# A change to a kernel

A Trainium2 kernel in raw Bass. Each change is traced through the code before it is run; then its result is given, and at the end why.

## The inputs

From the reference program:

~~~python
D_MODEL = 1024
BATCH = 1
SEQ = 256
DEPTH = 1
N_HEADS = 8
QK_NOPE_DIM = 64
QK_ROPE_DIM = 32
V_HEAD_DIM = 64
Q_LORA_RANK = 256
KV_LORA_RANK = 256
ROPE_THETA = 10000.0
ATTN_WIDTH = N_HEADS * V_HEAD_DIM
Q_BLOCK = 128
FOURIER_GROUPS = 8
FOURIER_GROUP_DIM = 64
FOURIER_WIDTH = FOURIER_GROUPS * FOURIER_GROUP_DIM
N_BRANCHES = 2
N_EXPERT_GROUPS = 4
EXPERTS_PER_GROUP = 8
N_EXPERTS = N_EXPERT_GROUPS * EXPERTS_PER_GROUP
TOP_K_INNER = 2
D_EXPERT = 256
N_ADA = 6
EPS = 1e-6
IN_SIZES = (Q_LORA_RANK, KV_LORA_RANK, QK_ROPE_DIM, FOURIER_WIDTH, N_BRANCHES * D_MODEL)
IN_SPLITS = tuple(int(v) for v in np.cumsum(IN_SIZES)[:-1])
IN_COLS = int(sum(IN_SIZES))
DEPTH_2 = 2
GRID_W = 64
CTX_LEN = 256
HEAD_DIM = 64
NA_HEADS = D_MODEL // 2 // HEAD_DIM
NA_WIN_ROWS = 8
NA_WIN_COLS = 16
DIFF_HEAD_DIM = 64
DIFF_V_DIM = 2 * DIFF_HEAD_DIM
DIFF_HEADS = D_MODEL // 2 // DIFF_V_DIM
NA_WIDTH = NA_HEADS * HEAD_DIM
DIFF_QK_WIDTH = DIFF_HEADS * 2 * DIFF_HEAD_DIM
N_MOD = 9
def setup_inputs(seed=0):
    out = dict(first_inputs(seed))
    for name, value in second_inputs(seed + 1).items():
        if name != "x":
            out[name + "_2"] = value
    return out
def setup_inputs(seed=0):
    import zlib
    import numpy as np
    out = dict(_drawn_inputs(seed))
    spreads = {}
    factors = {'g_norm_mix': 8.0,
     'g_q_lat': 8.0,
     'g_kv_lat': 8.0,
     'b_gates': 8.0,
     'g_norm_ffn': 2.821,
     'b_router_group': 6.133,
     'b_router_expert': 8.0,
     'na_rpb_2': 6.134}
    for name, (base, spread) in spreads.items():
        noise = np.random.default_rng([zlib.crc32(name.encode()), seed]).standard_normal(out[name].shape)
        drawn = base * np.exp(spread * noise) if base else spread * noise
        out[name] = __import__('jax').numpy.asarray(drawn.astype(out[name].dtype))
    for name, factor in factors.items():
        out[name] = (out[name] * factor).astype(out[name].dtype)
    return out
~~~

## The kernel

This version passes the check below. Parts that the changes do not touch are left out, as marked.

~~~python
import concourse.bass as bass
from concourse import mybir
from contextlib import ExitStack
import numpy as np
P = 128
D = 1024
KD = D // P
S = 256
TB = S // P
EPS = 1e-6
H1, NOPE, ROPE, VD = 8, 64, 32, 64
QKD = NOPE + ROPE
LORA = 256
KL = LORA // P
NG, NE8 = 4, 8
NEXP = NG * NE8
# ... lines 17 to 19 left out
NA_H, DF_H, HD = 8, 4, 64
# ... lines 21 to 24 left out
PAGE = 2048
SLOTS = 3
UNIT_PAGES = 3
# ... lines 28 to 37 left out
PAGE_AT, _n = {}, 0
# ... lines 39 to 43 left out
    PAGE_AT[_name] = _n
    _n += _c
NPAGES = _n
G_AT = (7, 8, 9, 10, 11, 12, 13, 14)
UP_AT = {"uq": 4, "uk": 5, "uv": 6}
BR_AT = 15
# ... lines 50 to 65 left out
MOE_PAGES = NEXP * UNIT_PAGES
GSLOTS = S // P + NG - 1
NUNIT = NEXP
JOBS = [(_u, _j) for _u in range(NE8) for _j in range(2)] + [(_u, 1 + _u // NE8) for _u in range(NE8, NUNIT)]
NJOB = len(JOBS)
DONE_AT = {_u: _t for _t, (_u, _j) in enumerate(JOBS)}
MOD_JOBS = list(range(1, 16)) + list(range(17, 37, 2))
assert len(MOD_JOBS) == MOD_AT["ctx_ff"] - MOD_AT["moe"]
assert MOD_AT["ctx_ff"] + 6 == (MOD0 + 40) // 2 and 2 * MOD_AT["ff11"] >= MOD1 + 64
def build(nc, pages, mpages, acts, vecs, mbias, small):
    f32, f32r, bf16, i32 = mybir.dt.float32, mybir.dt.float32r, mybir.dt.bfloat16, mybir.dt.int32
    ALU, ACT, AX = mybir.AluOpType, mybir.ActivationFunctionType, mybir.AxisListType
    ctx = ExitStack()
    with ctx:
        def sb(name, shape, dt=f32):
            return ctx.enter_context(nc.sbuf_tensor(name, shape, dt))
        sems = {}
        def sem(name):
            if name not in sems:
# ... lines 85 to 90 stand in the diff
        MACC = sb("MACC", [P, 2, 2, FU])
        HT = sb("HT", [P, KD, S])
# ... lines 93 to 98 stand in the diff
        YCH, YCL = YC2[:, 0], YC2[:, 1]
        with nc.sbuf_tensor("XRR", [P, KD * S], f32r) as XRR:
            pass
        XR = sb("XR", [P, KD, S])
        RT = sb("RT", [P, 2 * S])
# ... lines 104 to 111 left out
        SIL = sb("SIL", [P, 2, S])
        MSK = sb("MSK", [P, S])
# ... lines 114 to 117 left out
        WRT = sb("WRT", [P, KD, NG + NEXP])
        BRT = sb("BRT", [P, NG + NEXP])
        REV = sb("REV", [P, NE8])
# ... lines 121 to 133 left out
        with nc.sbuf_tensor("RR", [P, 11008], f32r) as RR:
# ... lines 135 to 161 left out
        YT = reg(4096, TB, D)
        RW = reg(8192, 8, 80)
        LGT = reg(2048, S, parts=NG + NEXP)
        EM = [reg(8832, TB, P), reg(3840, TB, P)]
# ... lines 166 to 168 left out
        CWS = reg(10624, GSLOTS, NE8)
        IOTA, TRI, PIDX = reg(9088, P), reg(9088 + P, P), reg(9088 + 2 * P, 1)
        GI = RW[:, 7, 64:64 + NG].bitcast(i32)
        OH, CW8 = RW[:, 3, 0:TB * NG].rearrange("p (t g) -> p t g", t=TB), RW[:, 3, 16:32].rearrange("p (t e) -> p t e", t=TB)
        HID = MSK[:].rearrange("p (j n) -> p j n", j=2)
        HTT = WRT[:].rearrange("p k n -> p (k n)")[:, 0:2 * P].rearrange("p (j n) -> p j n", j=2)
        XRf = XR[:].rearrange("p k t -> p (k t)")
        PAIRH = [W6[:, 0:2, :], W6[:, 4:6, :]]
        PAIRL = [W6[:, 2:4, :].rearrange("p a (k n) -> p a k n", k=KD), YC2]
        XG = [tuple(x[:, 4 * a:4 * a + 4, :].rearrange("p k (h n) -> p (k h) n", h=2) for x in (YH, YL)) for a in range(2)]
        XG.append(tuple(RR[:, a * D:(a + 1) * D].rearrange("p (k n) -> p k n", k=KD) for a in range(2)))
# ... lines 180 to 204 stand in the diff
        KA = reg(1024, 4, 2 * S)
        VA = reg(3072, NKT, 512)
        P2 = reg(5120, 2, 2, 512)
# ... lines 208 to 226 left out
        PS = [ctx.enter_context(nc.psum_tensor(f"bank{b}", [P, 512], f32)) for b in range(8)]
        ACC, GU, MODB, MISC = (0, 1, 2, 3), (4, 5), 6, 7
        TURN = 4
# ... lines 230 to 236 left out
        def down_low(u):
            low = XRR if u % 2 else RR[:, 6144:6144 + PAGE]
            return [low[:, j * D:(j + 1) * D] for j in range(2)]
        def out_banks(j):
            return (5, 6) if j == 1 else (0, 1)
# ... lines 242 to 247 left out
        slot = [sem(f"page_in_{i}") for i in range(SLOTS)]
# ... lines 249 to 254 left out
        s_tile = sem("tile_done")
        s_fa = sem("act_read_tile")
# ... lines 257 to 261 left out
        s_mhi, s_mlo = sem("expert_page_hi"), sem("expert_page_lo")
        s_gu, s_gsil, s_ghid, s_gturn, s_ght, s_gdown = (sem("expert_gate_up"), sem("expert_silu"), sem("expert_hid"),
                                                         sem("expert_turned"), sem("expert_hid_copied"), sem("expert_down"))
        s_os, s_osl, s_sct, s_scd = (sem("group_out_high"), sem("group_out_low"), sem("group_scattered"),
                                     sem("group_added"))
        s_em, s_gat, s_xh, s_xl, s_aux, s_auxd = (sem("group_onehot"), sem("group_gathered"), sem("group_hi"), sem("group_lo"),
# ... lines 268 to 278 left out
        def tile(name, n, banks, reader, page=None, own=None, free=None):
# ... lines 280 to 296 left out
        PA = {name: at - (MOE_PAGES if at > PAGE_AT["moe"] else 0) for name, at in PAGE_AT.items()}
        RPAGES = NPAGES - MOE_PAGES
# ... lines 299 to 314 left out
        def key(h):
# ... lines 316 to 336 left out
        for half in range(2):
            for kind in range(2):
                for q in (2 * half, 2 * half + 1):
                    tile(f"br{'af'[kind]}{q}", 1, ((2, 3), (4, 5))[kind][q % 2:q % 2 + 1], "dve",
                         page=BR_AT + 2 * half + kind if q % 2 else None)
# ... lines 342 to 411 left out
        prev_free, last = {}, {}
        for key in order:
# ... lines 414 to 425 left out
        OPERANDS = {"y": (YH, YL), "yc": (YCH, YCL)}
# ... lines 427 to 484 left out
        def _(sp):
            def page(p, i=0):
                if p >= SLOTS:
                    sp.wait_ge(s_lo, i * 2 * UNIT_PAGES + (p + 1 - SLOTS))
                src = MIX_ORDER[p] if p in MIX_ORDER and isinstance(i, int) else \
                    MID_ORDER[p] if p in MID_ORDER and isinstance(i, int) else \
                    i * 2 * UNIT_PAGES + p + (MOE_PAGES if p >= PA["ctx_ff"] else 0)
                sp.dma_start(raw[:, p % SLOTS, :], pages[src]).then_inc(slot[p % SLOTS], 16)
            def mod_page(m, i=0):
                if m >= MSLOTS:
                    sp.wait_ge(s_macc, i * 2 + (m + 1 - MSLOTS))
                sp.dma_start(mraw[:, m % MSLOTS, :], mpages[mod_at(m) if isinstance(i, int) else i * 2 + m]).then_inc(mslot[m % MSLOTS], 16)
            for m in range(MOD_AT["gates"]):
                sp.dma_start(FIRST[m], mpages[m].rearrange("p (k n) -> p k n", k=KD)).then_inc(sem(f"first_in_{m}"), 16)
# ... lines 499 to 501 left out
            for p in range(1, PA["moe"]):
                if p == SLOTS - 1:
                    mod_page(8)
                    sp.wait_ge(sem("first_rows"), len(FIRST))
                    sp.dma_start(WKR, small["wkr"]).then_inc(sem("in_small"), 16)
                    sp.dma_start(ROTA, small["rota"]).then_inc(sem("in_small"), 16)
                page(p)
                if p == SLOTS - 1:
                    for dst, src in ((IDENT[:], small["ident"]),
# ... lines 511 to 514 left out
                        sp.dma_start(dst, src).then_inc(sem("in_small"), 16)
                    sp.dma_start(MB[:, 16:NMOD, :], mbias[:, 16:NMOD, :]).then_inc(sem("in_mb_rest"), 16)
# ... lines 517 to 520 left out
            sp.wait_ge(sem("group_known"), 1)
            def group_page(j):
                return nc.values_load(GI[0:1, j:j + 1], engines=[mybir.EngineType.SP], min_val=PAGE_AT["moe"],
                                      max_val=PAGE_AT["moe"] + (NG - 1) * NE8 * UNIT_PAGES,
                                      skip_runtime_bounds_check_because="the group's number is held to the last one on the chip")
            first = [group_page(0)]
# ... lines 527 to 549 stand in the diff
                    for p in range(PA["proj_a"], PA["ff01"]):
                        page(p)
                        if p in behind:
                            mod_page(MOD_AT["mixer"] + behind[p])
                    mod_page(MOD_AT["mixer"] + 4)
                elif name == "cin":
                    for p in range(PA["cin"], PA["ff11"]):
                        page(p)
                        for m in {0: (0,), 4: (1,), 6: (2,), 8: (3,), 10: (4,), 12: (5,)}.get(p - PA["cin"], ()):
# ... lines 559 to 565 stand in the diff
                    units(sp, PASSES[name][5], unit)
        @block.gpsimd
        def _(pool):
            def rest(p, i=0):
                pool.wait_ge(s_hi, i * SLOTS + (p + 1))
                nc.gpsimd.tensor_tensor(WL[:, p % SLOTS, :], raw[:, p % SLOTS, :], WH[:, p % SLOTS, :].bitcast(f32),
                                        ALU.subtract).then_inc(s_lo, 1)
            chain = [0]
            def link(ins):
                chain[0] += 1
                ins.then_inc(sem("pool_chain"), 1)
                pool.wait_ge(sem("pool_chain"), chain[0])
            p_ = nc.gpsimd
# ... lines 579 to 600 left out
            p_.tensor_scalar(ANG, ANG, PI, -PI, ALU.min, ALU.max).then_inc(sem("ang"), 1)
# ... lines 602 to 607 left out
            for half in range(2):
                cols = slice(half * PAGE // 2, (half + 1) * PAGE // 2)
                pool.wait_ge(*((sem("start_half_high"), 1), (s_hi, 1))[half])
                last = p_.tensor_tensor(WL[:, 0, cols], raw[:, 0, cols], WH[:, 0, cols].bitcast(f32), ALU.subtract)
            last.then_inc(s_lo, 1)
            rest(1)
            ring(2, PA["ctx_ff"] - 2)
# ... lines 615 to 647 stand in the diff
                norm_low_page(n)
                at = behind
            ring(at, RPAGES - at)
        @block.tensor
        def _(pe):
# ... lines 653 to 661 left out
            def arrived(p, i=0):
                pe.wait_ge(s_lo, i * 2 * UNIT_PAGES + (p + 1))
# ... lines 664 to 686 left out
            def norm_groups(n):
                ps = opened(pe, f"ss{n}")
                pe.wait_ge(s_sq, NCH * (n + 1))
                for k in range(KD):
                    rows = slice(GW * (k % NG4), GW * (k % NG4 + 1))
                    last = mm(ps[rows, 0:S], ONES[:, 0:GW], XR[:, k, :], start=(k < NG4), stop=(k >= KD - NG4),
                              skip_group_check=True)
# ... lines 694 to 705 left out
            def tile_page(ps, x, w, high, low):
                for k in range(KD):
# ... lines 708 to 713 left out
                    for h in range(2):
                        last = mm(ps[:, h * S:(h + 1) * S], w(0, k, h), x[1][:, k, :], start=False, stop=(k == KD - 1),
                                  skip_group_check=True)
# ... lines 717 to 792 left out
            def first_rows(m):
                pe.wait_ge(sem(f"first_in_{m}"), 16)
                for k in range(KD):
                    rows = slice(GW * (k % NG4), GW * (k % NG4 + 1))
# ... lines 797 to 799 left out
            def first_turn(m):
                pe.wait_ge(sem("first_copied"), m + 1)
                for b in range(2):
                    c = S + 2 * m + b
                    last = mm(PS[MODB][:, c:c + 1], ROWS[m % 4][:, b * P:(b + 1) * P], ONE_OF, start=True, stop=True,
                              skip_group_check=True)
# ... lines 806 to 1003 left out
            GATE_UP, SPARE = (2, 3), 5
            def logits():
                ps = opened(pe, "rt")
                for k in range(KD):
                    pe.wait_ge(s_yf, KD + k + 1)
                    last = mm(ps[0:NG + NEXP, 0:S], WRT[:, k, :], XS[:, k, :], start=(k == 0), stop=(k == KD - 1),
                              skip_group_check=True)
# ... lines 1011 to 1031 left out
            def gather(j, r):
                ps = PS[gather_bank(j, r)]
                if r == 0:
                    pe.wait_ge(s_em, j + 1)
                    if j == 2:
# ... lines 1037 to 1052 stand in the diff
                elif j == 0:
                    pe.wait_ge(sem("comb"), 1)
                for t in range(TB):
                    nc.tensor.transpose(ps[:, t * P:(t + 1) * P], EM[j % 2][:, t, :], IDENT[:])
                for t in range(TB):
                    last = mm(ps[:, S:S + NE8], EM[j % 2][:, t, :], CW8[:, t, :], start=(t == 0), stop=(t == TB - 1),
                              skip_group_check=True)
                last.then_inc(s_aux, 1)
            def to_tokens(ps, slots, r):
                for b in range(2):
                    k = 2 * r + b
                    for j in slots:
                        for part in OS[j]:
                            last = mm(ps[:, b * S:(b + 1) * S], part[:, k * P:(k + 1) * P], ET[:, j % 3, :],
                                      start=(j == slots[0] and part is OS[j][0]), stop=(j == slots[-1] and part is OS[j][1]),
                                      skip_group_check=True)
                return last
            def scatter(g, r):
# ... lines 1071 to 1075 left out
                    pe.wait_ge(s_scd, 4 * g + r)
                to_tokens(PS[SPARE], slots, r).then_inc(s_sct, 1)
            def last_scatter():
                for r in range(4):
# ... lines 1080 to 1086 stand in the diff
                hi = PAIRH[u % 2].rearrange("p a (k n) -> p k a n", k=KD)
                lo = PAIRL[u % 2].rearrange("p a k n -> p k a n")
                if half == 0:
                    pe.wait_ge(s_mhi, 2 * (u + 1))
                    if t > 1:
                        pe.wait_ge(s_ghid, t - 1)
                    if u % NE8 == 0:
                        pe.wait_ge(s_xl, 2 * (j + 1))
                for k in range(6) if half == 0 else range(6, KD):
                    mm(out, x[0][:, k, :], hi[:, k, :, :], start=(k == 0), stop=False, skip_group_check=True)
                    mm(out, x[1][:, k, :], hi[:, k, :, :], start=False, stop=False, skip_group_check=True)
                if half == 0:
                    return
# ... lines 1100 to 1111 stand in the diff
                if part == 0:
                    pe.wait_ge(s_xl, 1)
                pe.wait_ge(sem("expert_first_half_low"), part + 1)
                hi = PAIRH[0][:, part, :].rearrange("p (k n) -> p k n", k=KD)
                lo = PAIRL[0][:, part]
                for k in range(KD):
                    if k == KD // 2:
                        if part == 0:
                            pe.wait_ge(s_xl, 2)
                        pe.wait_ge(*low_done(0, part))
                    last = mm3x(ps[:, part * S:(part + 1) * S], [a[:, k, :] for a in x], [w[:, k, :] for w in (hi, lo)],
                                k == 0, k == KD - 1)
                if part:
                    last.then_inc(s_gu, 1)
            def turn_hid(t):
                pe.wait_ge(s_ghid, t + 1)
                pe.wait_ge(s_ght, t)
                if t == 0:
# ... lines 1130 to 1136 stand in the diff
                u, slot_j = JOBS[t]
                pe.wait_ge(s_ght, t + 1)
                pe.wait_ge(sem(f"expert_down_in_{u % 2}"), 16 * (u // 2 + 1))
                if u % NE8 == 0:
                    if slot_j == 1:
                        pe.wait_ge(s_xl, 6)
                    if slot_j > 1:
                        pe.wait_ge(s_osl, 2 if slot_j == 2 else 2 * slot_j)
                if u in SPLIT_DOWN:
# ... lines 1146 to 1148 left out
                    for j in range(2):
                        for n in range(2):
                            o, cols = PS[out_banks(slot_j)[n]][:, :], slice(n * 512, (n + 1) * 512)
                            mm(o, HTH[:, j, :], wh[j][:, cols], start=False, stop=False, skip_group_check=True)
                            mm(o, HTL[:, j, :], wh[j][:, cols], start=False, stop=False, skip_group_check=True)
                            last = mm(o, HTH[:, j, :], wl[j][:, cols], start=False, stop=(u % NE8 == NE8 - 1 and j == 1),
                                      skip_group_check=True)
# ... lines 1156 to 1161 stand in the diff
                                  start=(u % NE8 == 0 and j == 0), stop=(u % NE8 == NE8 - 1 and j == 1), skip_group_check=True)
                last.then_inc(s_gdown, 1)
            logits()
# ... lines 1165 to 1176 left out
            for t in range(NJOB):
# ... lines 1178 to 1200 left out
                if t == NJOB - 4:
                    pe.wait_ge(s_macc, MOD_AT["ctx_ff"])
# ... lines 1203 to 1242 left out
            for a in range(NA_N + 3):
                if a < NA_N:
# ... lines 1245 to 1250 left out
                    for side in range(2):
                        rows = slice(HD * side, HD * (side + 1))
# ... lines 1253 to 1391 left out
        def _(act):
            f = nc.scalar.activation
            chain = [0]
            def link(ins):
                chain[0] += 1
                ins.then_inc(s_ac, 1)
                act.wait_ge(s_ac, chain[0])
# ... lines 1399 to 1449 left out
            at, cap = [0], [PA["ctx_ff"] - 1]
            def after(p):
                while at[0] <= min(p + SLOTS, cap[0]):
                    split(at[0])
                    at[0] += 1
# ... lines 1455 to 1553 left out
            def copy1(h):
                ps = filled(act, f"pt{h}")
                f(PT1[:, h % 2, :, :], ps[:, :].rearrange("p (a t) -> p a t", a=2), ACT.Copy).then_inc(sem("pt1"), 1)
# ... lines 1557 to 1570 left out
            def expert_split(u, part):
                act.wait_ge(*expert_in(u, part))
                if u > 1:
                    act.wait_ge(s_gu, DONE_AT[u - 2] + 1)
                f(PAIRH[u % 2][:, part, :], expert_raw(u, part), ACT.Copy).then_inc(s_mhi, 1)
# ... lines 1576 to 1586 stand in the diff
                act.wait_ge(sem(f"expert_down_in_{u % 2}"), 16 * (u // 2 + 1))
                if u > 2:
                    act.wait_ge(s_gdown, DONE_AT[u - 2] + 1)
                for j in range(2):
                    last = f(down_high(u)[j], down_page(u)[:, j * D:(j + 1) * D], ACT.Copy)
                last.then_inc(sem("expert_down_high"), 1)
            def out_copy(j):
                act.wait_ge(s_gdown, 15 if j == 0 else NE8 * (j + 1))
                if j > 1:
                    act.wait_ge(s_sct, 4 * (j - 1))
                for n in range(2):
                    f(OS[j][0][:, n * 512:(n + 1) * 512], PS[out_banks(j)[n]][:, :], ACT.Copy).then_inc(s_os, 1)
            for a in range(4):
                act.wait_ge(sem("tokens_turned"), a + 1)
                f(YT[:, a // 2, (a % 2) * 512:(a % 2) * 512 + 512], PS[1 + a][:, :], ACT.Copy).then_inc(sem("tokens_copied"), 1)
            routing_exp()
            act.wait_ge(s_page, PA["ctx_ff"])
            gathered_hi(0, 0)
            def split_halves(part):
                act.wait_ge(*expert_in(0, part))
# ... lines 1607 to 1615 left out
            for t in range(NJOB):
                u, j = JOBS[t]
                e = u % NE8
                if t:
                    hid_copy(t - 1)
# ... lines 1621 to 1628 stand in the diff
                    expert_split(1, 0)
# ... lines 1630 to 1636 stand in the diff
                    if j == 2:
                        out_copy(0)
                    out_copy(j - 1)
                if 1 < j < GSLOTS - 1 and e in (5, 6):
# ... lines 1641 to 1644 left out
                if t == NJOB - 5:
                    act.wait_ge(sem("in_ctx"), 16)
                    act.wait_ge(s_gdown, 32)
                    norm_squares(2)
                if t == NJOB - 4:
                    norm_groups_copy(2)
                if t == NJOB - 3:
# ... lines 1652 to 1661 stand in the diff
            norm_squares(3, "acc_moe")
            ff_pass("ctx_ff", (nothing, lambda: norm_groups_copy(3), nothing, nothing, lambda: norm_groups_copy(4)))
            norm_squares(5, "acc_ctx")
            ff_pass("ff00", (nothing, lambda: norm_groups_copy(5)))
# ... lines 1666 to 1759 left out
        def _(dve):
            v = nc.vector
            chain = [0]
            def link(ins):
                chain[0] += 1
                ins.then_inc(s_dc, 1)
                dve.wait_ge(s_dc, chain[0])
# ... lines 1767 to 1808 left out
            def norm_low(n, q):
                src, dst, gname, goff, sc, sh, vi = NORMS[n]
                hi, lo = OPERANDS[dst]
# ... lines 1812 to 2025 left out
            hi, lo = OPERANDS["y"]
            for half in range(2):
# ... lines 2028 to 2030 left out
                for q in (2 * half, 2 * half + 1):
# ... lines 2032 to 2035 left out
                    v.tensor_tensor(lo[:, k, :], two(ps), hi[:, k, :].bitcast(f32), ALU.subtract).then_inc(sem("merged"), 1)
# ... lines 2037 to 2042 left out
            dve.wait_ge(s_modev, MOD_AT["moe"] - 1)
            norm(1)
            dve.wait_ge(sem("iota"), 1)
            v.tensor_scalar(TRI, IOTA, PIDX, None, ALU.is_gt).then_inc(sem("triangle"), 1)
# ... lines 2047 to 2072 left out
            v.tensor_tensor(oh, eq, over(gs, NG), ALU.is_equal).then_inc(sem("rt_gd"), 1)
# ... lines 2074 to 2077 left out
            el = rw(5, TB, NE8)
            link(v.tensor_reduce(el, big.rearrange("p t g e -> p t e g"), AX.X, ALU.add))
            m1, pm = RW[:, 6, 4:6], RW[:, 6, 6:8]
            d1, oh1, oh2 = rw(2, TB, NE8, off=16), rw(3, TB, NE8, off=16), rw(3, TB, NE8, off=32)
# ... lines 2082 to 2102 stand in the diff
            def onehot(j):
                at = here if j else dest
                if j > 1:
                    dve.wait_ge(s_aux, j - 1)
# ... lines 2107 to 2112 stand in the diff
            onehot(1)
            link(v.tensor_reduce(m1, el, AX.X, ALU.max))
            link(v.tensor_tensor(d1, el, over(m1, NE8), ALU.is_equal))
            link(v.tensor_tensor(d1, d1, rev8, ALU.mult))
# ... lines 2117 to 2125 left out
            v.tensor_tensor(RW[:, 1, 8:10], m2, m1, ALU.subtract).then_inc(sem("rt_d2"), 1)
# ... lines 2127 to 2133 left out
            link(v.tensor_tensor(w1, w1, gp, ALU.mult))
            link(v.tensor_tensor(w2, w2, gp, ALU.mult))
            link(v.tensor_tensor(oh1, oh1, over(w1, NE8), ALU.mult))
# ... lines 2137 to 2142 stand in the diff
                v.tensor_tensor(XGL[j][:, k, :], ps[:, :].rearrange("p (k n) -> p k n", k=4),
                                XGH[j][:, k, :].bitcast(f32), ALU.subtract).then_inc(s_xl, 1)
            def aux_copy(j):
                dve.wait_ge(s_aux, j + 1)
                ps = PS[aux_bank(j)]
                v.tensor_copy(ET[:, j % 3, :], ps[:, 0:S]).then_inc(s_auxd, 1)
                v.tensor_copy(CWS[:, j, :], ps[:, S:S + NE8]).then_inc(s_auxd, 1)
# ... lines 2150 to 2156 left out
            def hidden_low(t):
                dve.wait_ge(s_ght, t + 1)
# ... lines 2159 to 2179 left out
            def expert_low(u, part):
                dve.wait_ge(s_mhi, 2 * u + part + 1)
                v.tensor_tensor(PAIRL[u % 2][:, part].rearrange("p k n -> p (k n)"), expert_raw(u, part),
                                PAIRH[u % 2][:, part, :].bitcast(f32), ALU.subtract).then_inc(low_done(u, part)[0], 1)
# ... lines 2184 to 2191 left out
            for t in range(NJOB):
                u, j = JOBS[t]
                e = u % NE8
                dve.wait_ge(s_gsil, t + 1)
                if t:
# ... lines 2197 to 2203 stand in the diff
                    gathered_lo(2, 0)
                    gathered_lo(2, 1)
                    aux_copy(2)
# ... lines 2207 to 2391 left out
            for q in range(4):
                ps = filled(dve, "cb", q)
                k = slice(2 * q, 2 * q + 2)
                hi, lo = OPERANDS["yc"]
# ... lines 2396 to 2423 left out
    def put(name, x, at=0, width=PAGE):
# ... lines 2425 to 2433 left out
    for name, key in (("uq", "w_uq"), ("uk", "w_uk"), ("uv", "w_uv")):
        w = a[key][0].reshape(KL, P, -1).transpose(1, 0, 2).reshape(1, P, -1)
        put(name, w, width=w.shape[2])
    for i, key in enumerate(("w_branch_attn", "w_branch_fourier")):
# ... lines 2438 to 2442 left out
    moe = np.concatenate([_ff_pages(a["w_expert_gate"][0, e], a["w_expert_up"][0, e], a["w_expert_down"][0, e])
                          for e in range(NEXP)])
# ... lines 2445 to 2522 left out
~~~

## The check

Each version is built for the chip and then run in the instruction-level simulator with its race detector on. The run must end, and the outputs must be finite and agree with the reference within bounds. A version can fail by a data race, a semaphore race, a deadlock, NaN or inf, wrong values, a read of memory that it has not written, or a refusal by the build. The simulator fills memory that was never written with NaN and refuses most reads of bytes that still belong to an earlier tile.

## Change 1, to the kernel above

~~~diff
--- before.py
+++ after.py
@@ -85,6 +85,8 @@
                 sems[name] = ctx.enter_context(nc.semaphore(name))
             return sems[name]
         raw = sb("raw", [P, SLOTS, PAGE])
+        with nc.sbuf_tensor("W6F", [P, 2 * SLOTS, PAGE], f32) as W6F:
+            pass
         W6 = sb("W6", [P, 2 * SLOTS, PAGE], f32r)
         WH, WL = W6[:, 0:SLOTS, :], W6[:, SLOTS:2 * SLOTS, :]
         mraw = sb("mraw", [P, MSLOTS, PAGE])
@@ -93,6 +95,8 @@
         with nc.sbuf_tensor("CTR", [P, KD * S], f32r) as CTR:
             pass
         CT = sb("CT", [P, KD, S])
+        with nc.sbuf_tensor("YHF", [P, KD * S], f32) as YHF:
+            pass
         YH = sb("YH", [P, KD, S], f32r)
         YL = sb("YL", [P, KD, S], f32r)
         YC2 = sb("YC2", [P, 2, KD, S], f32r)
@@ -180,25 +184,30 @@
         XG_OF = (0, 1, 2, 1, 0)
         XGH, XGL = ([XG[a][i] for a in XG_OF] for i in range(2))
         EARLY = [(0, 0), (0, 1)]
+        LAST, WHOLE, HALF = GSLOTS - 1, NUNIT - NE8, P // 2
+        XWHOLE = YHF[:, 0:D // 2].rearrange("p (k n) -> p k n", k=KD)
+        RING = [raw[:, i, :] for i in range(SLOTS)] + [W6F[:, i, :] for i in (0, 1, 3, 4, 2, 5)]
+        RING_BEHIND = {3 + i: WHOLE - 2 + (page > 3) for i, page in enumerate((0, 1, 3, 4, 2, 5))}
+        def ring_page(u, part):
+            return 2 * (u - WHOLE) + part
         def expert_raw(u, part):
+            if u >= WHOLE:
+                return RING[ring_page(u, part) % len(RING)]
             return raw[:, (2 * u + part) % SLOTS, :]
         def expert_in(u, part):
+            if u >= WHOLE:
+                n = ring_page(u, part)
+                return sem(f"expert_ring_in_{n % len(RING)}"), 16 * (n // len(RING) + 1)
             n = 2 * u + part
             return sem(f"expert_page_in_{n % SLOTS}"), 16 * (n // SLOTS + 1)
-        BY_VECTOR = [(u, 1) for u in range(NE8 + 2, NUNIT - 2, 2)]
-        BY_POOL = [(u, part) for u in range(1, NUNIT) for part in range(2) if (u, part) not in BY_VECTOR]
+        BY_VECTOR = [(u, 1) for u in range(NE8 + 2, WHOLE, 2)]
+        BY_POOL = [(u, part) for u in range(1, WHOLE) for part in range(2) if (u, part) not in BY_VECTOR]
         def low_done(u, part):
             if (u, part) in EARLY:
                 return sem("expert_early_low"), EARLY.index((u, part)) + 1
             if (u, part) in BY_VECTOR:
                 return sem("expert_vector_low"), BY_VECTOR.index((u, part)) + 1
             return s_mlo, BY_POOL.index((u, part)) + 1
-        def low_parts(u, part):
-            if u == NUNIT - 1 and part == 0:
-                return [x[:, 4:8, :] for x in (YH, YL)]
-            return [PAIRL[u % 2][:, part, 4 * h:4 * h + 4, :] for h in range(2)]
-        def low_of(u, part, k):
-            return low_parts(u, part)[k // 4][:, k % 4, :]
         def down_page(u):
             return reg(6144, PAGE) if u % 2 == 0 else XRf if u < 3 * NE8 else reg(4096, PAGE)
         QA = reg(0, 4, S)
@@ -527,23 +536,39 @@
             def expert_page(u, part):
                 return pages[first[u // NE8] + (UNIT_PAGES * (u % NE8) + part)]
             sp.wait_ge(s_lo, PA["ctx_ff"])
-            for u in range(NUNIT + 1):
-                if u < NUNIT:
-                    for part in range(2):
-                        if 2 * u + part >= SLOTS:
-                            sp.wait_ge(*low_done((2 * u + part - SLOTS) // 2, (2 * u + part - SLOTS) % 2))
-                        sp.dma_start(expert_raw(u, part), expert_page(u, part)).then_inc(expert_in(u, part)[0], 16)
-                if u == 1:
+            def expert_pages(u):
+                for part in range(2):
+                    n = 2 * u + part
+                    if u >= WHOLE and ring_page(u, part) in RING_BEHIND:
+                        sp.wait_ge(s_gu, DONE_AT[RING_BEHIND[ring_page(u, part)]] + 1)
+                    elif u >= WHOLE and ring_page(u, part) >= len(RING):
+                        sp.wait_ge(s_gu, DONE_AT[WHOLE + (ring_page(u, part) - len(RING)) // 2] + 1)
+                    elif n >= SLOTS:
+                        sp.wait_ge(*low_done((n - SLOTS) // 2, (n - SLOTS) % 2))
+                    sp.dma_start(expert_raw(u, part), expert_page(u, part)).then_inc(expert_in(u, part)[0], 16)
+            def expert_down(u):
+                if u > 1:
+                    sp.wait_ge(s_gdown, DONE_AT[u - 2] + 1)
+                sp.dma_start(down_page(u), expert_page(u, 2)).then_inc(sem(f"expert_down_in_{u % 2}"), 16)
+            expert_pages(0)
+            for u in range(NUNIT):
+                if u < WHOLE:
+                    expert_pages(u + 1)
+                if u == WHOLE:
+                    expert_pages(u + 1)
+                if WHOLE <= u < NUNIT - 2:
+                    expert_pages(u + 2)
+                if u == 0:
                     first += [group_page(j) for j in range(1, NG)]
+                if u == NUNIT - 1:
+                    sp.wait_ge(s_gu, DONE_AT[NUNIT - 3] + 1)
+                    page(PA["ctx_ff"])
+                    page(PA["ctx_ff"] + 1)
+                expert_down(u)
                 if u:
-                    if u > 2:
-                        sp.wait_ge(s_gdown, DONE_AT[u - 3] + 1)
-                    sp.dma_start(down_page(u - 1), expert_page(u - 1, 2)).then_inc(sem(f"expert_down_in_{(u - 1) % 2}"), 16)
-                if u > 1:
                     for t in range(NJOB):
-                        if JOBS[t][0] == u - 1 and t in MOD_JOBS:
+                        if JOBS[t][0] == u and t in MOD_JOBS:
                             mod_page(MOD_AT["moe"] + MOD_JOBS.index(t))
-            sp.wait_ge(*low_done(NUNIT - 1, 1))
             for name in ("ctx_ff", "ff00", "mixer", "ff01", "ff10", "cin", "ff11"):
                 if name == "mixer":
                     behind = {PA["proj_a"] + 1: 0, PA["proj_a"] + 2: 1, PA["proj_b"] + 1: 2, PA["proj_b"] + 3: 3}
@@ -559,7 +584,7 @@
                             mod_page(MOD_AT["cin"] + m)
                 else:
                     def unit(u, i, vectors, name=name):
-                        for q in range(UNIT_PAGES):
+                        for q in range(2 if name == "ctx_ff" and u == 0 else 0, UNIT_PAGES):
                             page(PA[name] + UNIT_PAGES * u + q, i)
                         if vectors and MOD_AT[name] + u < NMODP:
                             mod_page(MOD_AT[name] + u, i)
@@ -615,33 +640,28 @@
             p_.iota(IOTA, [[1, P]], base=0, channel_multiplier=0, allow_small_or_imprecise_dtypes=True)
             p_.iota(PIDX, [[0, 1]], base=0, channel_multiplier=1, allow_small_or_imprecise_dtypes=True)\
                 .then_inc(sem("iota"), 1)
-            for u in range(1, NUNIT):
+            for u in range(1, WHOLE):
                 for part in range(2):
                     if (u, part) not in BY_POOL:
                         continue
                     pool.wait_ge(s_mhi, 2 * u + part + 1)
-                    if u < NUNIT - 1:
-                        p_.tensor_tensor(PAIRL[u % 2][:, part].rearrange("p k n -> p (k n)"), expert_raw(u, part),
-                                         PAIRH[u % 2][:, part, :].bitcast(f32), ALU.subtract).then_inc(s_mlo, 1)
-                        continue
-                    for h, low in enumerate(low_parts(u, part)):
-                        half = slice(h * PAGE // 2, (h + 1) * PAGE // 2)
-                        last = p_.tensor_tensor(low.rearrange("p k n -> p (k n)"), expert_raw(u, part)[:, half],
-                                                PAIRH[u % 2][:, part, half].bitcast(f32), ALU.subtract)
-                    last.then_inc(s_mlo, 1)
+                    p_.tensor_tensor(PAIRL[u % 2][:, part].rearrange("p k n -> p (k n)"), expert_raw(u, part),
+                                     PAIRH[u % 2][:, part, :].bitcast(f32), ALU.subtract).then_inc(s_mlo, 1)
                 if u - 1 in SPLIT_DOWN:
                     pool.wait_ge(sem("expert_down_high"), u - 1)
                     for j in range(2):
                         last = p_.tensor_tensor(down_low(u - 1)[j], down_page(u - 1)[:, j * D:(j + 1) * D],
                                                 down_high(u - 1)[j].bitcast(f32), ALU.subtract)
                     last.then_inc(sem("expert_down_low"), 1)
+            pool.wait_ge(s_gu, DONE_AT[NUNIT - 4] + 1)
+            rest(PA["ctx_ff"])
             pool.wait_ge(s_gu, NJOB)
             def norm_low_page(n):
                 hi, lo = OPERANDS[NORMS[n][1]]
                 pool.wait_ge(s_yf, KD * (n + 1))
                 p_.tensor_tensor(lo[:].rearrange("p k n -> p (k n)"), XR[:].rearrange("p k n -> p (k n)"),
                                  hi[:].rearrange("p k n -> p (k n)").bitcast(f32), ALU.subtract).then_inc(s_y, KD)
-            at = PA["ctx_ff"]
+            at = PA["ctx_ff"] + 1
             for (name, u), n in CAST_BEHIND.items():
                 behind = PASSES[name][0] + UNIT_PAGES * (u + 1) + SLOTS + 1
                 ring(at, behind - at)
@@ -1037,16 +1057,21 @@
                         pe.wait_ge(s_auxd, 4)
                     if j > 2:
                         pe.wait_ge(s_scd, 4 * (j - 2))
+                elif j == LAST:
+                    pe.wait_ge(sem("last_tokens"), 1)
                 elif j > 2:
                     pe.wait_ge(s_xl, 2 * j + 1)
+                m = HALF if j == LAST else P
                 for k in range(4):
                     for t in range(TB):
-                        last = mm(ps[:, k * P:(k + 1) * P], YT[:, t, (4 * r + k) * P:(4 * r + k + 1) * P], EM[j % 2][:, t, :],
+                        last = mm(ps[:, k * P:k * P + m], YT[:, t, (4 * r + k) * P:(4 * r + k + 1) * P], EM[j % 2][:, t, 0:m],
                                   start=(t == 0), stop=(t == TB - 1), skip_group_check=True)
                 last.then_inc(s_gat, 1)
             def aux(j):
                 ps = PS[aux_bank(j)]
-                if j > 2:
+                if j == LAST:
+                    pe.wait_ge(sem("last_tokens"), 2)
+                elif j > 2:
                     pe.wait_ge(s_xl, 2 * j + 2)
                 elif j == 2:
                     pe.wait_ge(s_auxd, 2)
@@ -1080,7 +1105,26 @@
                     if r % 2 == 0:
                         pe.wait_ge(s_osl, 2 * (GSLOTS - 1) + r // 2 + 1)
                     to_tokens(opened(pe, "acc_moe", r), (GSLOTS - 1,), r).then_inc(s_tile, 1)
+            def gate_up_whole(t, half):
+                u, j = JOBS[t]
+                ps = PS[GATE_UP[t % 2]]
+                w = [expert_raw(u, part).rearrange("p (k n) -> p k n", k=KD) for part in range(2)]
+                if half == 0:
+                    for part in range(2):
+                        pe.wait_ge(*expert_in(u, part))
+                    pe.wait_ge(s_ghid, t - 1)
+                    if u == WHOLE:
+                        pe.wait_ge(sem("last_tokens"), 2)
+                for k in range(6) if half == 0 else range(6, KD):
+                    for part in range(2):
+                        last = mm(ps[HALF * part:HALF * (part + 1), 0:S], XWHOLE[:, k, :], w[part][:, k, :],
+                                  start=(k == 0), stop=(k == KD - 1), skip_group_check=True)
+                if half:
+                    last.then_inc(s_gu, 1)
             def gate_up(t, half):
+                if JOBS[t][1] == LAST:
+                    gate_up_whole(t, half)
+                    return
                 u, j = JOBS[t]
                 ps, x = PS[GATE_UP[t % 2]], (XGH[j], XGL[j])
                 out = ps[:, :].rearrange("p (a n) -> p a n", a=2)
@@ -1100,12 +1144,7 @@
                 for part in range(2):
                     pe.wait_ge(*low_done(u, part))
                 for k in range(KD):
-                    if u < NUNIT - 1:
-                        last = mm(out, x[0][:, k, :], lo[:, k, :, :], start=False, stop=(k == KD - 1), skip_group_check=True)
-                        continue
-                    for part in range(2):
-                        last = mm(out[:, part, :], x[0][:, k, :], low_of(u, part, k), start=False, stop=(k == KD - 1),
-                                  skip_group_check=True)
+                    last = mm(out, x[0][:, k, :], lo[:, k, :, :], start=False, stop=(k == KD - 1), skip_group_check=True)
                 last.then_inc(s_gu, 1)
             def early_gate_up(part):
                 ps, x = PS[GATE_UP[0]], (XGH[0], XGL[0])
@@ -1130,7 +1169,7 @@
                     pe.wait_ge(s_auxd, 6)
                 if t in MOD_JOBS and t <= 15:
                     pe.wait_ge(s_modev, MOD_AT["moe"] + MOD_JOBS.index(t))
-                for j in range(2):
+                for j in range(1 if JOBS[t][1] == LAST else 2):
                     last = nc.tensor.transpose(PS[TURN][:, j * P:(j + 1) * P], HID[:, j, :], IDENT[:])
                 last.then_inc(s_gturn, 1)
             def down(t):
@@ -1156,6 +1195,15 @@
                     last.then_inc(s_gdown, 1)
                     return
                 w = down_page(u)
+                if slot_j == LAST:
+                    for n in range(2):
+                        for j in range(2):
+                            half = slice(HALF * j, HALF * (j + 1))
+                            last = mm(PS[out_banks(slot_j)[n]][half, :], HTT[:, 0, half],
+                                      w[:, j * D + n * 512:j * D + n * 512 + 512], start=(u == WHOLE), stop=(u == NUNIT - 1),
+                                      skip_group_check=True)
+                    last.then_inc(s_gdown, 1)
+                    return
                 for j in range(2):
                     for n in range(2):
                         last = mm(PS[out_banks(slot_j)[n]][:, :], HTT[:, j, :], w[:, j * D + n * 512:j * D + n * 512 + 512],
@@ -1576,11 +1624,18 @@
             def gathered_hi(j, r):
                 act.wait_ge(s_gat, 2 * j + r + 1)
                 ps = PS[gather_bank(j, r)]
-                f(XGH[j][:, 4 * r:4 * r + 4, :], ps[:, :].rearrange("p (k n) -> p k n", k=4), ACT.Copy).then_inc(s_xh, 1)
+                rows = ps[:, :].rearrange("p (k n) -> p k n", k=4)
+                if j == LAST:
+                    f(XWHOLE[:, 4 * r:4 * r + 4, :], rows[:, :, 0:HALF], ACT.Copy).then_inc(sem("last_tokens"), 1)
+                    return
+                f(XGH[j][:, 4 * r:4 * r + 4, :], rows, ACT.Copy).then_inc(s_xh, 1)
             def hid_copy(t):
                 act.wait_ge(s_gturn, t + 1)
                 if t:
                     act.wait_ge(s_gdown, t)
+                if JOBS[t][1] == LAST:
+                    f(HTT[:, 0, :], PS[TURN][:, 0:P], ACT.Copy).then_inc(s_ght, 1)
+                    return
                 f(HTH if t in SPLIT_JOBS else HTT, PS[TURN][:, 0:2 * P].rearrange("p (j n) -> p j n", j=2), ACT.Copy)\
                     .then_inc(s_ght, 1)
             def down_split(u):
@@ -1621,8 +1676,11 @@
                 act.wait_ge(s_gu, t + 1)
                 if t > 1:
                     act.wait_ge(s_ghid, t - 1)
-                f(SIL[:, t % 2, :].rearrange("p (j n) -> p j n", j=2),
-                  PS[2 + t % 2][:, :].rearrange("p (j g n) -> p j g n", j=2, g=2)[:, :, 0, :], ACT.Silu).then_inc(s_gsil, 1)
+                if j == LAST:
+                    f(SIL[:, t % 2, 0:P], PS[2 + t % 2][:, 0:P], ACT.Silu).then_inc(s_gsil, 1)
+                else:
+                    f(SIL[:, t % 2, :].rearrange("p (j n) -> p j n", j=2),
+                      PS[2 + t % 2][:, :].rearrange("p (j g n) -> p j g n", j=2, g=2)[:, :, 0, :], ACT.Silu).then_inc(s_gsil, 1)
                 if t == 0:
                     gathered_hi(2, 0)
                     gathered_hi(2, 1)
@@ -1630,7 +1688,7 @@
                     expert_split(1, 1)
                 if j == 0 and u in SPLIT_DOWN:
                     down_split(u)
-                if DONE_AT[u] == t and u + 2 < NUNIT:
+                if DONE_AT[u] == t and u + 2 < WHOLE:
                     expert_split(u + 2, 0)
                     expert_split(u + 2, 1)
                 if j > 1 and e == 0:
@@ -1652,10 +1710,10 @@
                     norm_root(2)
                 if t == NJOB - 2:
                     norm_scaled(2, range(0, 3))
+                    cap[0] = RPAGES - 1
+                    after(PA["ctx_ff"] - SLOTS)
                 if t == NJOB - 1:
                     norm_scaled(2, range(3, KD))
-            cap[0] = RPAGES - 1
-            after(PA["ctx_ff"] - SLOTS)
             hid_copy(NJOB - 1)
             after(PA["ctx_ff"] - 1)
             out_copy(GSLOTS - 1)
@@ -2082,21 +2140,23 @@
             dve.wait_ge(sem("ranked"), 1)
             rk = PS[5][:, 0:TB * NG].rearrange("p (t g) -> p t g", t=TB)
             cnt, big7 = PS[5][:, TB * NG:TB * NG + NG], lambda a, n: RW[:, 7, a:a + n]
-            rev, most, top = REV[:, 4:8], big7(0, 1), big7(1, 1)
-            largest, begin, gid = big7(4, NG), big7(8, NG), big7(12, NG)
-            link(v.tensor_reduce(most, cnt, AX.X, ALU.max))
-            link(v.scalar_tensor_tensor(out=largest, in0=cnt, scalar=most, in1=rev, op0=ALU.is_ge, op1=ALU.mult))
-            link(v.tensor_reduce(top, largest, AX.X, ALU.max))
-            link(v.scalar_tensor_tensor(out=gid, in0=rev, scalar=top, in1=rev, op0=ALU.is_lt, op1=ALU.subtract))
-            link(v.tensor_scalar(gid[:, 0:1], top, -1.0, 1.0, ALU.mult, ALU.add))
-            link(v.tensor_scalar(gid, gid, float(NE8 * UNIT_PAGES), float(PAGE_AT["moe"] + 3 * NE8 * UNIT_PAGES), ALU.mult, ALU.add))
+            rev = REV[:, 4:8]
+            key, place, begin, gid = big7(4, NG), big7(8, NG), big7(12, NG), big7(48, NG)
+            pairs = big7(32, NG * NG).rearrange("p (a b) -> p a b", a=NG)
+            def along(x, axis):
+                return x.unsqueeze(axis).broadcast_to([P, NG, NG])
+            link(v.scalar_tensor_tensor(out=key, in0=cnt, scalar=2.0 * NG, in1=rev, op0=ALU.mult, op1=ALU.add))
+            link(v.tensor_tensor(pairs, along(key, 2), along(key, 1), ALU.is_ge))
+            link(v.tensor_reduce(place, pairs, AX.X, ALU.add))
+            link(v.tensor_tensor(pairs, along(place, 1), along(rev, 2), ALU.is_equal))
+            link(v.tensor_tensor(pairs, pairs, along(rev, 1), ALU.mult))
+            link(v.tensor_reduce(gid, pairs, AX.X, ALU.add))
+            link(v.tensor_scalar(gid, gid, -float(NE8 * UNIT_PAGES), float(PAGE_AT["moe"] + NG * NE8 * UNIT_PAGES), ALU.mult, ALU.add))
             v.tensor_copy(GI, gid).then_inc(sem("group_known"), 1)
             sr = big7(20, TB * NG).rearrange("p (t g) -> p t g", t=TB)
             dest, here = big7(28, TB), big7(30, TB)
-            link(v.scalar_tensor_tensor(out=begin, in0=rev, scalar=top, in1=rev, op0=ALU.is_lt, op1=ALU.add))
-            link(v.tensor_scalar(begin, begin, -float(P), 6.0 * P, ALU.mult, ALU.add))
-            link(v.tensor_scalar(largest, rev, top, None, ALU.is_equal))
-            link(v.scalar_tensor_tensor(out=begin, in0=largest, scalar=1.0, in1=begin, op0=ALU.is_lt, op1=ALU.mult))
+            link(v.scalar_tensor_tensor(out=begin, in0=place, scalar=float(NG), in1=place, op0=ALU.is_lt, op1=ALU.subtract))
+            link(v.tensor_scalar(begin, begin, float(P), float(NG * P), ALU.mult, ALU.add))
             link(v.tensor_tensor(sr, begin.unsqueeze(1).broadcast_to([P, TB, NG]), rk, ALU.add))
             link(v.tensor_tensor(sr, sr, oh, ALU.mult))
             link(v.tensor_reduce(dest, sr, AX.X, ALU.add))
@@ -2107,6 +2167,11 @@
                 if j:
                     link(v.tensor_scalar(here, dest, -float(P * j), None, ALU.add))
                 for t in range(TB):
+                    if j == LAST:
+                        last = v.tensor_scalar(EM[j % 2][:, t, :].rearrange("p (a n) -> p a n", a=2),
+                                               IOTA[:, 0:HALF].unsqueeze(1).broadcast_to([P, 2, HALF]), at[:, t:t + 1], None,
+                                               ALU.is_equal)
+                        continue
                     last = v.tensor_scalar(EM[j % 2][:, t, :], IOTA, at[:, t:t + 1], None, ALU.is_equal)
                 last.then_inc(s_em, 1)
             onehot(0)
@@ -2137,6 +2202,8 @@
             link(v.tensor_tensor(oh2, oh2, over(w2, NE8), ALU.mult))
             v.tensor_tensor(oh1, oh1, oh2, ALU.add).then_inc(sem("comb"), 1)
             def gathered_lo(j, r):
+                if j == LAST:
+                    return
                 dve.wait_ge(s_xh, 2 * j + r + 1)
                 ps = PS[gather_bank(j, r)]
                 k = slice(4 * r, 4 * r + 4)
@@ -2197,7 +2264,11 @@
                     dve.wait_ge(s_gturn, t)
                 if e == 0:
                     dve.wait_ge(s_auxd, 2 * (j + 1))
-                v.scalar_tensor_tensor(out=HID, in0=SIL[:, t % 2, :].rearrange("p (j n) -> p j n", j=2), scalar=CWS[:, j, e:e + 1],
+                if j == LAST:
+                    v.scalar_tensor_tensor(out=HID[:, 0, :], in0=SIL[:, t % 2, 0:P], scalar=CWS[:, j, e:e + 1],
+                                           in1=PS[2 + t % 2][:, P:2 * P], op0=ALU.mult, op1=ALU.mult).then_inc(s_ghid, 1)
+                else:
+                    v.scalar_tensor_tensor(out=HID, in0=SIL[:, t % 2, :].rearrange("p (j n) -> p j n", j=2), scalar=CWS[:, j, e:e + 1],
                                        in1=PS[2 + t % 2][:, :].rearrange("p (j g n) -> p j g n", j=2, g=2)[:, :, 1, :],
                                        op0=ALU.mult, op1=ALU.mult).then_inc(s_ghid, 1)
                 if t == 0:
~~~

### Trace

1. Hunks in order.
 - Aliases `W6F` over `W6` and `YHF` over `YH`, both f32.
 - New `LAST`, `WHOLE`, `HALF`, `XWHOLE`, `RING`, `RING_BEHIND`. `expert_raw`/`expert_in` switch to a nine-place ring for `u >= WHOLE`, `BY_VECTOR`/`BY_POOL` stop at `WHOLE`, and `low_parts`/`low_of` go.
 - SP page loop rewritten; two `ctx_ff` pages issued early; `unit` skips them.
 - Pool: the special last unit goes; `rest(PA["ctx_ff"])` comes earlier.
 - PE: `gather`, `aux`, `gate_up_whole`, `turn_hid`, `down` for the last slot.
 - ACT: `gathered_hi`, `hid_copy`, Silu, an earlier `after`.
 - DVE: groups ranked by size, `onehot` doubled for slot 4, `gathered_lo` skipped, HID narrower.

2. Constants. `GSLOTS` = 2+4-1 = 5, so `LAST` = 4 and `WHOLE` = 24. `NJOB` = 16+24 = 40, and for `u >= 8` `DONE_AT[u]` = u+8: unit 22 is t=30, 24 is t=32, 31 is t=39.

3. Does slot 4 hold its tokens in 64 places? The old code gives `rev` = 4,3,2,1: `1 - top` plus 3 must be the group number 4-top. `key` = 8*cnt + rev is distinct per group. `place` counts keys not above its own, so the largest gets 4 and the smallest 1. `begin` is ((place<4) - place)*128 + 512: place 4 gives 0, 3 gives 256, 2 gives 384, 1 gives 512. The smallest of four groups of 256 tokens has at most 64, the second at most 128. It fits.

4. Do page numbers agree? `pairs[a,b]` = (place[b] == rev[a]) times rev[b]; summed over b, `gid[a]` is the `rev` of the group with place 4-a. Then -24*rev + moe + 96 = moe + 24*(4-rev). For a=0 this is the largest group, matching units 0..7 in slots 0 and 1. The range stays within 0..72 above `moe`. Columns: key 4..7, place 8..11, begin 12..15, sr 20..27, dest/here 28..31, pairs 32..47, gid 48..51, GI 64..67; row width is 80. Each step but the copy into `GI` is in `link`, so the same-queue read after write has its wait. Left-out users of columns 32..51 cannot be seen.

5. Arithmetic of the half slot. `onehot(4)` writes the one-hot of 64 places twice, so ET and CWS hold each place on rows n and 64+n. `gate_up_whole` writes rows 64*part, columns 0:256, from page `part`. The old Silu view "(j g n)" shows a page holds 128 gate then 128 up columns. So Silu on 0:128 and the product with 128:256 give hidden half `part` on rows 64*part. The single transpose puts (part, place) on columns. `down` sends `HTT[:, 0, half]` against `w[:, j*D ...]` into rows `half`. Both row halves carry partial sums, which the duplicated ET rows add in `to_tokens`. Correct.

6. Does `start` in one half wipe the other? Rows 0..63 are quadrants 0 and 1, rows 64..127 quadrants 2 and 3. The Trainium skill's PSUM page says a first matmul clears written-bits only in the bank times the quadrants it writes. Groups interleaved over k are therefore independent. In `down`, each bank half gets start at u=24, j fixed, and stop at 31. All 128 rows are written before Silu reads them.

7. Operand types: `XWHOLE`, raw, `W6F`, `HTT` and `down_page` are f32, so no f32/f32r pair is mixed. `XWHOLE` is 8x64 = 512 of YHF's 2048 elements. These are YH[:, 0:2], inside slot 0's high half, last read at t=14; slot 4 is gathered while j=3. The write increments `last_tokens`; `gather(4,1)` waits for 1, `aux(4)` and the first whole gate for 2.

8. Does a later write hit `XWHOLE`? `norm_scaled(2)` starts at t=38. The old kernel kept slot 4 in YH[:, 0:4] to t=39 and moved unit 31's first low part out of YCH, so that norm goes to YCH. No collision.

9. Ring. n=0,1,2 go to raw 0,1,2, waiting on lows of pages 45, 46, 47, which are the previous occupants. n=3..8 go to W6 pages 0,1,3,4,2,5, waiting on units 22,22,22,23,22,23. Pages 0..3 belong to even units (`PAIRH[0]`, `PAIRL[0]`), 4 and 5 to odd ones: right. n=9 waits for unit 24, 11 for 25, 15 for 27, whose page was n=6: right. Counts are 16*(n//9+1) on nine semaphores. PE waited on lows before `s_gu`, so ACT, Pool and DVE accesses precede the DMA.

10. Can SP hang? Old order was pages(u), down(u-1), mod pages of u-1; new order is pages(u+1), down(u), mod pages of u, the same sequence up to 24. At u=24 it needs `s_gu` 31 before issuing down(24), and jobs up to t=30 need only downs up to 22. At u=29 pages(31) needs 36. At u=31 `s_gu` 38 needs units up to 29, all issued. No cycle.

11. Early `ctx_ff` pages. The raw places last hold n=9,10,11 (units 28 and 29); the wait of 38 covers t=37. ACT calls `split(ctx_ff)` in t=38 after `s_gu` 39. Pool's `rest` writes WL[ctx_ff % 3], W6 page 3, 4 or 5, after `s_gu` 37. Would it hit unit 31's pages n=14 (W6 3) or n=15 (W6 4)? Only if ctx_ff is 0 or 1 modulo 3. Branch pages are 15..18, and the merged operand suggests four output pages 19..22, so ctx_ff = 23, remainder 2, page 5, last read by unit 28 at t=36. The table is left out, but the chosen wait fits exactly this.

12. Splits of 24 and 25 into W6 0 and 1 follow `s_gu` 40; the remaining Pool rests follow `s_gu` `NJOB`. Pool now continues from ctx_ff+1, without a gap. `unit` skips q 0 and 1 for u=0 only; whether `units` rolls unit 0 into a loop is left out.

13. Counts that shrink: `s_xl` and `s_xh` stop at 8, `s_mhi` at 48. Printed waits above those belong to slot 4 and are bypassed; `expert_split` stops at 23. The DVE calls of `expert_low` and scatter's waits are left out.

14. Weighing. Every printed count closes. The riskiest access is Pool's early `rest` into W6, closed by `pool.wait_ge(s_gu, DONE_AT[NUNIT - 4] + 1)` with page 5; next comes the skip in `unit`. The remaining risk is in unseen lines, chiefly a hang or a race. The forecast is a pass.

Verdict before the run: it passes the check (chance of passing: 75 in 100).

### Result

The version passed the check. It also gave the right result on a Trainium2 chip.

## Why change 1 passed

A near version failed with a data race:

~~~text
RaceCondition: Single-core race (core 0)
WRITE(RT) without proper synchronization with prior op READ(RT) which is PE instruction #2770, but this WRITE is only synchronized with PE instructions through #2768.
Prior Instruction I-5244 :  PE Matmult out=[dt.float32@bank2_set+32768:[[512, 64], [1, 256]]] in=[dt.float32@W6F_set+2048:[[12288, 128], [1, 256]], dt.float32@RT_set:[[512, 128], [1, 64]]] start_tensor_calc=True stop_tensor_calc=False tile_size=(128, 64) tile_position=(0, 64) 
[cut]
~~~

From that version to this one:

~~~diff
--- before.py
+++ after.py
@@ -96,4 +96,6 @@
             pass
         CT = sb("CT", [P, KD, S])
+        with nc.sbuf_tensor("YHF", [P, KD * S], f32) as YHF:
+            pass
         YH = sb("YH", [P, KD, S], f32r)
         YL = sb("YL", [P, KD, S], f32r)
@@ -184,5 +186,5 @@
         EARLY = [(0, 0), (0, 1)]
         LAST, WHOLE, HALF = GSLOTS - 1, NUNIT - NE8, P // 2
-        XWHOLE = RT[:].rearrange("p (k n) -> p k n", k=KD)
+        XWHOLE = YHF[:, 0:D // 2].rearrange("p (k n) -> p k n", k=KD)
         RING = [raw[:, i, :] for i in range(SLOTS)] + [W6F[:, i, :] for i in (0, 1, 3, 4, 2, 5)]
         RING_BEHIND = {3 + i: WHOLE - 2 + (page > 3) for i, page in enumerate((0, 1, 3, 4, 2, 5))}
~~~

The place most easily broken is the life of slot 4's tokens. `gate_up_whole` reads `XWHOLE` as stationary operand until t=39, while the next phase's norm already runs in the last jobs: `norm_squares(2)` at `NJOB - 5`, `norm_root(2)` at `NJOB - 3`, `norm_scaled(2, ...)` at `NJOB - 2` and `NJOB - 1`.

The line that keeps it right is `XWHOLE = YHF[:, 0:D // 2]...`. These bytes lie in slot 0's high half, last read as slot 0 at t=14. The old kernel already held slot 4 there through t=39.

The near version put `XWHOLE` in `RT`. Its message names the pair's reader: bank 2, `tile_position=(0, 64)`, stationary `RT`, moving operand at W6F element 2048, which is page 1. That is ring place 4; an odd part there is n=13, so unit 30, part 1, t=38, k=0. A write to `RT` was ordered only through PE #2768, and the read was #2770. The writer is not named and the users of `RT` are left out; likely it is the early norm.

The deciding rule comes from the message: a rewrite must be ordered after the last PE read. The old kernel had no `XWHOLE` in `RT`.

The trace in hindsight. The forecast was right. Step 8 decided it: slot 4 stays in bytes where the old kernel held it to t=39, and `norm_scaled(2)` was inferred to write YCH. Step 11's "ctx_ff = 23" is a guess from a left-out table, and step 8's norm target is an inference. The simulator pass shows no collision there, though not the value 23. The pass also settles the doubts of steps 4, 12 and 13: the other users of the RW columns, the skip in `unit`, and the left-out waits. The near version's fault shows that the place step 8 examined was the live one.

To carry over. When an operand moves into a borrowed buffer, find that buffer's next writer, including a following phase that starts early, and the wait that orders it after the operand's last matmul read.
